# A change to a kernel

A Trainium2 kernel in raw Bass. Each change is traced through the code before it is run; then its result is given, and at the end why.

## The inputs

From the reference program:

~~~python
D_MODEL = 1024
BATCH = 1
SEQ = 256
DEPTH = 1
DEC_BATCH = 8
DEC_SEQ = 1
PAST_LEN = 2048
PAGE_SIZE = 128
HEAD_DIM = 64
ATT_HEADS = 8
ATT_W = ATT_HEADS * HEAD_DIM
MEM_HEADS = 4
MEM_W = MEM_HEADS * HEAD_DIM
CONV_W = D_MODEL // 4
MIX_W = ATT_W + CONV_W + MEM_W
PROJ_W = 3 * ATT_W + MEM_W + 3 * CONV_W
N_MEM = 256
CONV_K = 3
MOBA_BLOCK = 256
MOBA_TOPK = 3
Q_BLOCK = 128
N_EXPERTS = 32
TOP_K = 4
D_FF = D_MODEL
SWIGLU_LIMIT = 7.0
SWIGLU_ALPHA = 1.702
EXPERT_BLOCK = 128
LN_EPS = 1e-5
DN_ALPHA = (2 * DEPTH) ** 0.25
DN_BETA = (8 * DEPTH) ** -0.25
kernel_name = 'moba_shortconv_memxattn_moe_step'
~~~

The reference program's inputs, by name, type and shape:

~~~text
x_prompt: float32 [1, 256, 1024]
x_sample: float32 [8, 1, 1024]
cache_k: float32 [1, 160, 128, 8, 64]
cache_v: float32 [1, 160, 128, 8, 64]
cache_mem_k: float32 [1, 8, 256, 4, 64]
cache_mem_v: float32 [1, 8, 256, 4, 64]
state_conv: float32 [1, 8, 2, 256]
page_table: int32 [8, 16]
mem_prompt: float32 [1, 256, 1024]
w_in: float32 [1, 1024, 2560]
w_mem_kv: float32 [1, 1024, 512]
w_conv: float32 [1, 3, 256]
g_mix: float32 [1, 1024]
w_out: float32 [1, 1024, 1024]
ln1_g: float32 [1, 1024]
ln1_b: float32 [1, 1024]
w_router: float32 [1, 1024, 32]
b_router: float32 [1, 32]
w_gate_up: float32 [1, 32, 1024, 2048]
b_gate_up: float32 [1, 32, 2048]
w_down: float32 [1, 32, 1024, 1024]
b_down: float32 [1, 32, 1024]
ln2_g: float32 [1, 1024]
ln2_b: float32 [1, 1024]
~~~

## The kernel

This version passes the check below. Parts that the changes do not touch are left out, as marked.

~~~python
from contextlib import ExitStack
import concourse.bass as bass
from concourse import mybir
ALU = mybir.AluOpType
ACT = mybir.ActivationFunctionType
AX = mybir.AxisListType
F32 = mybir.dt.float32
BF16 = mybir.dt.bfloat16
I32 = mybir.dt.int32
U32 = mybir.dt.uint32
BIG = 1.0e30
PARTS = 128
# ... lines 13 to 19 left out
def layer_kernel(nc, x_prompt, x_sample, cache_k, cache_v, cache_mem_k, cache_mem_v, state_conv, page_table,
# ... lines 21 to 24 left out
    D = x_prompt.shape[2]
    NP = x_prompt.shape[1]
    NS = x_sample.shape[0]
    T = NP + NS
    KC = D // PARTS
# ... lines 30 to 32 left out
    AW = HEADS * HD
    MW = MHEADS * HD
    NMEM = mem_prompt.shape[1]
    PAGES = page_table.shape[1]
# ... lines 37 to 40 left out
    PC = w_in.shape[2] // PARTS
    E = w_router.shape[2]
    FF = w_down.shape[2]
    TOPK = 4
    SLOTS = 32
    PAIR = 2 * SLOTS
# ... lines 47 to 50 left out
    HALF = D // 2
    QUARTER = D // 4
    DK = FF // (2 * PARTS)
    STAGED = 3
    QSCALE = HD ** -0.5
    ALPHA = 2.0 ** 0.25
# ... lines 57 to 65 left out
    with ctx:
# ... lines 67 to 71 left out
        gate_up_w = sb("gate_up_w", [PARTS, KC, 2 * FF])
        down_w = sb("down_w", [PARTS, KC, D])
        RA = sb("pages_a", [PARTS, PAGES * AW])
        RB = sb("pages_b", [PARTS, PAGES * AW + AW])
        ring = [RA, RB[:, 0:PAGES * AW]]
        x_rows = sb("x_rows", [PARTS, 3, D])
# ... lines 78 to 90 left out
        bank = [ctx.enter_context(nc.psum_tensor(f"bank{i}", [PARTS, 512], F32))[:, :] for i in range(8)]
        used = {"c": 0, "s": 0}
        def const(n, rows=PARTS):
# ... lines 94 to 97 left out
        def scratch(n, rows=PARTS):
# ... lines 99 to 107 left out
        at = PC * T
        at_scores = at
        scores = down_flat[:, at:at + PAGES * ROWS].rearrange("p (g r) -> p g r", g=PAGES)
        at += PAGES * ROWS
        mem_cols = down_flat[:, at:at + 4 * NMEM].rearrange("p (j t) -> p j t", j=4)
        stage = down_flat[:, at:at + 4 * NMEM]
        at += 4 * NMEM
        q_new = down_flat[0:NS, at:at + AW]
        at += AW
        qm_new = down_flat[0:NS, at:at + MW]
        at += MW
        assert at <= KC * D
        head_slope_eye = gate_up_w[:, 0, 0:HEADS * PARTS // 2].bitcast(BF16).rearrange("p (h c) -> p h c", h=HEADS)
        squares = gate_up_w[:, 0, :].rearrange("p (j t) -> p j t", j=KC)
        ln_gained = gate_up_w[:, 0, D:2 * D]
        ln1_gain, ln1_bias = gate_up_w[:, 1, 0:D], gate_up_w[:, 1, D:2 * D]
        k_new, v_new = gate_up_w[0:NS, 2, 0:AW], gate_up_w[0:NS, 2, AW:2 * AW]
        mem_v = down_flat[:, D:5 * D].rearrange("p (b g c) -> p b g c", b=NS, g=2)
        mem_k_homes = (work[:, 0:2 * AW], work[:, 4 * AW:6 * AW], down_flat[:, 0:D], stage)
        mem_k = [home.rearrange("p (b g c) -> p b g c", b=2, g=2) for home in mem_k_homes]
        mem_masked = gate_up_w[:, 2, 3 * AW:4 * AW].rearrange("p (q c) -> p q c", q=2)
        logits = gate_up_w[0:ROWS, 3, 0:PAST]
        w_o = gate_up_w[:, 4:8, :].rearrange("p s (u n) -> p (s u) n", u=2)
        mem_rows = work[:, 0:2 * D].rearrange("p (c d) -> p c d", c=2)
        mem_x = work[:, 2 * D:2 * D + KC * NMEM].rearrange("p (k t) -> p k t", k=KC)
# ... lines 133 to 137 left out
        q_wide = [gate_up_w[:, 1, 0:AW], gate_up_w[:, 3, 0:AW], RB[:, PAGES * AW:PAGES * AW + AW], gate_up_w[:, 4, 0:AW]]
# ... lines 139 to 142 left out
        bias_left = gate_up_w[0:3 * E, 3, :]
        bias_up = work[0:3 * E, 0:FF].bitcast(BF16)
        last_rows = gate_up_w[:, 3, 0:D]
        bias_down = last_rows[PAIR:PAIR + E]
        ln2_gain, ln2_bias = RA[:, 6 * D:7 * D], RA[:, 7 * D:8 * D]
        staged = RA[:, 0:STAGED * 2 * FF].rearrange("p (k n) -> p k n", k=STAGED)
        assert STAGED * 2 * FF <= 6 * D
        rb = {"n": 0}
        def part_b(n, rows=PARTS):
# ... lines 152 to 155 left out
        xg = part_b(HALF)
        xg_t = part_b(HALF).rearrange("p (j h s) -> p j h s", j=4, h=2)
        gate_v, up_v, sig_v, hid = part_b(QUARTER), part_b(QUARTER), part_b(QUARTER), part_b(QUARTER)
        hid_t = part_b(2 * PARTS).rearrange("p (r g s) -> p r g s", r=2, g=GROUPS)
        quad_rows = part_b(D)
        slot_hot = part_b(3 * PAIR).rearrange("p (c s) -> p c s", c=3)
        slot_weight_t, last_weight_t = part_b(T), part_b(T)
        expert_weight_t = last_weight_t[PAIR:PAIR + E]
        sums_room = part_b(KC * T)
        expert_sum = sums_room.rearrange("p (j t) -> p j t", j=KC)
        x_left = sums_room[:, 0:D]
        table_room = part_b(2 * TOPK * T)
        token_slots, token_weights = (table_room[:, a * TOPK * T:(a + 1) * TOPK * T].rearrange("p (t k) -> p t k", k=TOPK)
                                      for a in range(2))
        assert ENTRIES * E <= 2 * TOPK * T
# ... lines 171 to 173 left out
        pick_room = work[:, 6 * AW:6 * AW + TOPK * T]
        weight_parts = pick_room.rearrange("p (t k) -> p t k", k=TOPK)
        weight_hot = pick_room[:, 0:3 * TOPK * E].rearrange("p (c k e) -> p c k e", c=3, k=TOPK)
        slot_eq = pick_room[:, 0:3 * TOPK * PAIR].rearrange("p (c s k) -> p c s k", c=3, k=TOPK)
        onehot = work[:, 4 * AW:4 * AW + 3 * TOPK * E].rearrange("p (c k e) -> p c k e", c=3, k=TOPK)
        slot_hot_b = slot_hot.rearrange("p c s -> p (c s)")[:, 0:3 * PAIR // 2].bitcast(BF16).rearrange("p (c s) -> p c s", c=3)
        wide_cols = x_cols.rearrange("p k t -> p (k t)")
        x_pieces = [[wide_cols[:, 0:HALF], wide_cols[:, 2 * HALF:3 * HALF], work[:, D:D + HALF]],
                    [wide_cols[:, HALF:2 * HALF], wide_cols[:, 3 * HALF:4 * HALF], work[:, D + HALF:2 * D]],
                    [work[:, 5 * AW:5 * AW + HALF], sums_room[:, D:D + HALF], sums_room[:, D + HALF:2 * D]]]
# ... lines 184 to 190 stand in the diff
        ident = const(PARTS)
        ones = const(PARTS)
        tri = const(PARTS)
        ones_b, tri_b = const(PARTS // 2).bitcast(BF16), const(PARTS // 2).bitcast(BF16)
        dist = const(PARTS).bitcast(BF16)
        eps = const(1)
# ... lines 197 to 238 left out
        ln_s = scratch(3 * 8).rearrange("p (c i) -> p c i", c=3)
# ... lines 240 to 253 left out
        slot_id = scratch(PAIR)
# ... lines 255 to 258 left out
        conv_rows = gate_up_w[0:CONV_ROWS, 2, 2 * AW:2 * AW + 2 * PARTS]
# ... lines 260 to 270 left out
        router_in, ln2_in, bias_in = sem("router_in"), sem("ln2_in"), sem("bias_in")
        down_bias_in = sem("down_bias_in")
        sum_ready, sum_added = sem("token_columns_ready"), sem("token_columns_added")
        sums_zeroed, moe_ready, pieces_ready = sem("sums_zeroed"), sem("moe_rows_ready"), sem("bias_pieces")
# ... lines 275 to 311 left out
        rows_stored, conv_stored, y_ready = sem("key_value_rows_stored"), sem("conv_stored"), sem("y_ready")
        out_done, fin_sq, fin_rt = sem("outputs_stored"), sem("final_squares"), sem("final_root")
        gained, inv_ready, own_kept = sem("final_rows_gained"), sem("unit_inverse_sums"), sem("own_score_kept")
        rows_split = sem("token_rows_split")
        final_weight_ready = sem("final_weights")
        final_low_copied, final_high_copied = sem("final_low_rows_copied"), sem("final_high_rows_copied")
        page_f_ready, page_spread = sem("page_numbers"), sem("page_numbers_spread")
        lgt_ready, lgt_copied = sem("logit_parts"), sem("logit_parts_copied")
        sum_rows_ready = sem("logit_sum_rows")
        inverse_ready, prompt_logits_read = sem("sample_rms_inverse"), sem("prompt_logits_read")
        ring_in = [[sem("ring_a_low_in"), sem("ring_a_high_in")], [sem("ring_b_low_in"), sem("ring_b_high_in")]]
# ... lines 323 to 328 stand in the diff
                 [("mkv", j) for j in range(4)] + [("proj", CK + j) for j in range(8)] +
                 [("proj", CM + j) for j in range(4)] + [("qms", 0)] +
                 [("kr", 0), ("kr", 1), ("vr", 0), ("vr", 1), ("ks", 0), ("vs", 0), ("mr", 0), ("mr", 1)])
        tile_no = {t: i for i, t in enumerate(tiles)}
        SPREAD_AFTER = {("qs", 0): (0, 1), ("mkv", 0): (2,), ("mkv", 3): (3,), ("proj", CK + 2): (4,), ("proj", CV): (5,),
# ... lines 334 to 360 left out
        def ln_square(c):
            return gate_up_w[:, 0, 0:D]
        block = ctx.enter_context(nc.Block())
        @block.sync
        def _(sp):
            sp.dma_start(x_rows[:, 0:2, :], x_prompt[0].rearrange("(c p) d -> p c d", p=PARTS)).then_inc(x_in, 16)
            sp.dma_start(x_rows[0:NS, 2, :], x_sample[:, 0, :]).then_inc(x_in, 16)
# ... lines 368 to 381 left out
            sp.dma_start(ln1_gain, ln1_g[0][None, :].broadcast_to([PARTS, D])).then_inc(ln1_in, 16)
            sp.dma_start(ln1_bias, ln1_b[0][None, :].broadcast_to([PARTS, D])).then_inc(ln1_in, 16)
# ... lines 384 to 399 left out
            for part in range(2):
                sp.wait_ge(ring_in[(NS - 1) % 2][part], ring_total(NS - 1))
            sp.dma_start(ln2_gain, ln2_g[0][None, :].broadcast_to([PARTS, D])).then_inc(ln2_in, 16)
            sp.dma_start(ln2_bias, ln2_b[0][None, :].broadcast_to([PARTS, D])).then_inc(ln2_in, 16)
            sp.wait_ge(pieces_ready, 3)
            def load_gate_up(*tiles_k):
                for k in tiles_k:
                    sp.dma_start(gate_up_w[:, k, :], gu_k[0, :, k, :]).then_inc(gu_in[k], 16)
# ... lines 408 to 411 left out
            load_down(*range(at_scores // (2 * D)))
# ... lines 413 to 415 left out
            load_down(*range(at_scores // (2 * D), DK))
# ... lines 417 to 422 left out
            load_gate_up(0, 1)
            sp.wait_ge(table_ready, 1)
            def load_expert(e, first):
                last = sp.value_load(last_block[0:1, bass.ds(e - 1, 1)], min_val=0, max_val=MAX_BLOCKS - 1)
                for k in range(first, KC):
# ... lines 428 to 453 stand in the diff
        def _(pe):
            def tile_wait(i):
                if i >= 4:
                    pe.wait_ge(tile_copied, i - 3)
            def copied(t):
# ... lines 459 to 466 left out
            def row_pick(b):
                return ident[0:NS, b:b + 1].broadcast_to([NS, PARTS])
# ... lines 469 to 471 left out
            pe.matmul(bank[7][:, 0:NS], page_hot, page_nos, start=True, stop=True).then_inc(page_spread, 1)
            for i, (kind, n) in enumerate(tiles):
                out = bank[i % 4]
                tile_wait(i)
                if kind == "small":
                    if n == 0:
                        pe.wait_ge(smalls_in, 48)
                        last = pe.transpose(out[:, 0:KC], stage[0:KC, 0:PARTS], ident[0:KC, 0:KC])
                    elif n == 1:
                        for j in range(2):
                            last = pe.transpose(out[:, j * 3:j * 3 + 3], stage[0:3, 256 + j * 128:384 + j * 128], ident[0:3, 0:3])
                    else:
                        for j in range(2):
                            last = pe.transpose(out[:, j * 16:j * 16 + 16], stage[0:16, 512 + j * 128:640 + j * 128],
                                                ident[0:16, 0:16])
                elif kind == "xt":
                    pe.wait_ge(x_in, 32)
                    for c in range(3):
                        rows = PARTS if c < 2 else NS
                        last = pe.transpose(out[:, c * PARTS:c * PARTS + rows],
                                            x_rows[0:rows, c, n * PARTS:(n + 1) * PARTS], ident[0:rows, 0:rows])
                elif kind == "proj":
                    pe.wait_ge(w_q_in if n < CK else w_k_in if n < CV else w_v_in if n < CM else w_m_in if n < CC else w_ch_in, 16)
                    copied(("xt", KC - 1))
                    for k in range(KC):
                        w = w_in_a[:, k, n * PARTS:(n + 1) * PARTS] if n < 16 else \
                            w_in_b[:, k, (n - 16) * PARTS:(n - 15) * PARTS]
                        last = pe.matmul(out[:, 0:T], w, x_cols[:, k, :], start=(k == 0), stop=(k == KC - 1))
                elif kind == "mt":
                    pe.wait_ge(mem_in, 16)
                    for c in range(2):
                        last = pe.transpose(out[:, c * PARTS:(c + 1) * PARTS],
                                            mem_rows[:, c, n * PARTS:(n + 1) * PARTS], ident[:, :])
# ... lines 505 to 510 left out
                elif kind in ("qs", "ks", "vs", "qms"):
                    first, chunks = {"qs": (CQ, 4), "ks": (CK, 4), "vs": (CV, 4), "qms": (CM, 2)}[kind]
                    copied(("proj", first + chunks - 1))
                    for j in range(chunks):
                        last = pe.transpose(out[0:NS, j * PARTS:(j + 1) * PARTS], p_cols[:, first + j, NP:T], ident[:, :])
                else:
                    copied(("mkv", 3))
                    for j in range(4):
                        src = mem_cols[:, j, n * PARTS:(n + 1) * PARTS] if kind == "mr" else \
                            p_cols[:, (CK if kind == "kr" else CV) + j, n * PARTS:(n + 1) * PARTS]
                        last = pe.transpose(out[:, j * PARTS:(j + 1) * PARTS], src, ident[:, :])
# ... lines 522 to 525 left out
            def hold_clock(n, out, cols=512):
                for _ in range(n):
                    pe.matmul(out[:, 0:cols], ident, ident.unsqueeze(1).broadcast_to([PARTS, cols // PARTS, PARTS]),
# ... lines 529 to 685 left out
            for b in range(NS):
                out = bank[6 + b % 2]
                cols = slice(32 * (b // 4), 32 * (b // 4) + 32)
# ... lines 689 to 701 left out
                for grp in range(4):
                    part = slice(grp * PARTS, (grp + 1) * PARTS)
# ... lines 704 to 745 left out
            for half in range(2):
                pe.wait_ge(parts_copied, half + 1)
# ... lines 748 to 810 left out
            def gate_up_tile(e, side, k):
                pe.wait_ge(gu_in[k], e * 16 + 16)
# ... lines 813 to 832 left out
            def turn_hidden(n):
                pe.wait_ge(hd_ready, n + 1)
                for r in range(2):
                    last = pe.transpose(p_hid_t[:, r * PARTS:(r + 1) * PARTS],
                                        hid.rearrange("p (c r) -> p r c", r=2)[:, r, :], ident[:, :])
                last.then_inc(hdt_ready, 1)
            def turn_expert_weights():
                pe.wait_ge(tokens_ready, 1)
                pe.wait_ge(sums_zeroed, 1)
                for c in range(3):
                    rows = PARTS if c < 2 else NS
                    last = pe.matmul(bank[5][PAIR:PAIR + E, c * PARTS:c * PARTS + rows], expert_weight[0:rows, c, :],
                                     ident[0:rows, 0:rows], start=True, stop=True)
                last.then_inc(tokens_spread, 1)
            def down(n, e):
                pe.wait_ge(hdt_copied, n + 1)
                pe.wait_ge(dn_copied, 2 * n + 2)
                for k in range(DK):
                    pe.wait_ge(dn_in[k], e * 16 + 16)
                    for h in range(2):
                        for r in range(2):
                            at_row = h * PAIR + r * SLOTS
                            last = pe.matmul(p_down[at_row:at_row + SLOTS, :], hid_t[:, r, k, :],
                                             down_rows[:, k, r, h * HALF:(h + 1) * HALF],
                                             start=(k == 0), stop=(k == DK - 1))
                    last.then_inc(dn_used, 1)
            def add_quad(quad, d):
                pe.wait_ge(weight_ready, quad + 1)
                for u in range(KC):
# ... lines 862 to 864 left out
                    pe.matmul(bank[5 + u % 3][:, 0:T], quad_rows[:, u * PARTS:(u + 1) * PARTS], slot_weight_t,
# ... lines 866 to 879 left out
            def blocks_from(group, at):
                j, side = BLOCK_ORDER[at]
                q = group * 2 + j
                i, d = group * 4 + (2 * j + 2 - side), group * 4 + (2 * j + 1 - side)
                with pe.If(i < count):
# ... lines 885 to 903 left out
                    if at + 1 < len(BLOCK_ORDER):
                        blocks_from(group, at + 1)
                with pe.Else():
                    pass
            with pe.Fori(0, MAX_BLOCKS // 4) as group:
# ... lines 909 to 948 stand in the diff
                act.dma_start(page_of[:, :], page_table.rearrange("b g -> g b")).then_inc(pages_in, 16)
            act.dma_start(stage[0:KC, 0:PARTS], g_mix[0].rearrange("(j p) -> j p", p=PARTS)).then_inc(smalls_in, 16)
            act.dma_start(stage[0:3, 256:512], w_conv[0]).then_inc(smalls_in, 16)
            act.dma_start(stage[0:2 * NS, 512:768], state_conv[0].rearrange("b r c -> (b r) c")).then_inc(smalls_in, 16)
            for i, (kind, n) in enumerate(tiles):
                src = bank[i % 4]
                act.wait_ge(tile_ready, i + 1)
                scale = 1.0
# ... lines 957 to 959 left out
                elif kind == "xt":
                    dst, src = x_cols[:, n, :], src[:, 0:T]
                elif kind == "proj":
                    dst, src = p_cols[:, n, :], src[:, 0:T]
                    if n < CK or CM <= n < CB:
                        scale = QSCALE
# ... lines 966 to 975 left out
                act.activation(dst, src, ACT.Copy, scale=scale).then_inc(tile_copied, 1)
# ... lines 977 to 982 left out
            act.dma_start(conv_sample[0, :, 0, :], state_conv[0, :, 1, :]).then_inc(out_done, 16)
# ... lines 984 to 991 left out
            for i in range(NU + 2):
                if 1 <= i <= NU:
                    n = i - 1
                    act.wait_ge(inv_ready, n + 1)
                    for c, (a, z) in enumerate(spans(units[n][0])):
                        last = act.activation(probs[:, n % 2, a:z], probs[:, n % 2, a:z], ACT.Copy, scale=row_inv[:, n % 2, c:c + 1])
                    last.then_inc(norm_done, 1)
                if i < NU:
# ... lines 1000 to 1002 left out
                    for c, (a, z) in enumerate(spans(units[i][0])):
                        act.activation(probs[:, i % 2, a:z], bank[i % 2][:, a:z], ACT.Exp, bias=neg_max[:, i % 2, c:c + 1],
                                       accum_out=row_sum[:, i % 2, c:c + 1]).then_inc(exp_done, 1)
# ... lines 1006 to 1021 left out
            def layernorm_root(n, rows, c):
                act.wait_ge(res_ready, n)
                act.activation(ln_square(c)[0:rows], x_rows[0:rows, c, :], ACT.Square, bias=ln_s[0:rows, c, 2:3],
                               accum_out=ln_s[0:rows, c, 3:4]).then_inc(var_ready, 1)
# ... lines 1026 to 1031 left out
            act.activation(logits, logits, ACT.Exp, bias=stat[:, 2:3], accum_out=stat[:, 3:4]).then_inc(sm_exp, 1)
            act.activation(stat[:, 4:5], own, ACT.Exp, bias=stat[:, 2:3]).then_inc(sm_exp, 1)
# ... lines 1034 to 1043 left out
            for c in range(2):
                rows_c = slice(c * PARTS, (c + 1) * PARTS)
                act.activation(rms_p[:, 0, rows_c], bank[5][:, rows_c], ACT.Sqrt, bias=eps, scale=1.0 / AW)
                act.activation(rms_p[:, 1:3, rows_c], bank[4][:, :].rearrange("p (s t) -> p s t", s=2)[:, :, rows_c], ACT.Sqrt,
                               bias=eps, scale=1.0 / MW).then_inc(rt_ready, 1)
# ... lines 1049 to 1057 left out
            act.activation(mem_probs, bank[4][0:MROWS, 0:NMEM], ACT.Exp, bias=mstat[:, 0:1],
                           accum_out=mstat[:, 1:2]).then_inc(mm_exp, 1)
# ... lines 1060 to 1078 left out
            act.activation(o_cols[:, OMEM:OMEM + 2, NP:T], bank[5][:, 256:256 + 2 * NS].rearrange("p (j b) -> p j b", j=2),
                           ACT.Copy).then_inc(oc_copied, 1)
            act.wait_ge(ss_ready, 2)
            act.activation(rms_s[0:HD], bank[5][0:HD, 256:257], ACT.Sqrt, bias=eps[0:HD], scale=1.0 / AW)
            act.activation(rms_s[HD:PARTS], bank[5][HD:PARTS, 256:257], ACT.Sqrt, bias=eps[HD:PARTS], scale=1.0 / MW)\
               .then_inc(rt_ready, 1)
            for half in range(2):
                act.wait_ge(parts_ready, half + 1)
                act.wait_ge(inverse_ready, 1)
                act.activation(sample_parts[:, half, :], bank[half][:, :], ACT.Copy, scale=rms_s).then_inc(parts_copied, 1)
            layernorm_root(3, NS, 2)
            for i in range(2):
                act.wait_ge(x1t_ready, 5 + i)
                act.activation(o_cols[:, 4 * i:4 * i + 4, NP:T],
# ... lines 1093 to 1108 left out
            def keep_spread():
                for n in range(2 * TOPK):
                    act.wait_ge(tokens_spread, n + 1)
                    act.activation((token_slots, token_weights)[n // TOPK][:, :, n % TOPK], bank[6 + n % 2][:, 0:T], ACT.Copy)\
# ... lines 1113 to 1116 left out
            def keep_down_part(n):
                act.wait_ge(dn_used, n * DK + DK)
                for h in range(2):
                    act.activation(down_part[h * PAIR:h * PAIR + SLOTS, :], bank[1][h * PAIR + SLOTS:(h + 1) * PAIR, :], ACT.Copy)\
                       .then_inc(down_part_kept, 1)
            def sigmoid(n):
                act.wait_ge(g_ready, n + 1)
                act.activation(sig_v, gate_v, ACT.Sigmoid, scale=SW_ALPHA).then_inc(sg_ready, 1)
# ... lines 1125 to 1133 left out
            act.activation(expert_weight_t, bank[5][PAIR:PAIR + E, 0:T], ACT.Copy).then_inc(spread_kept, 1)
            def blocks_from(group, at):
                j, side = BLOCK_ORDER[at]
                q = group * 2 + j
                i, d = group * 4 + (2 * j + 2 - side), group * 4 + (2 * j + 1 - side)
                with act.If(i < count):
# ... lines 1140 to 1147 left out
                    if at + 1 < len(BLOCK_ORDER):
                        blocks_from(group, at + 1)
                with act.Else():
                    pass
            with act.Fori(0, MAX_BLOCKS // 4) as group:
                blocks_from(group, 0)
            copy_hidden(last_no)
# ... lines 1155 to 1168 stand in the diff
                pool.wait_ge(pool_n.sem, pool_n.on(instruction))
            def iota(dst, pattern, base=0, cm=0):
                return pool.iota(dst, pattern, base=base, channel_multiplier=cm, allow_small_or_imprecise_dtypes=True)
            step(pool.memset(ident, 0.0))
            pool.affine_select(ident, ident, [[-1, PARTS]], ALU.not_equal, 1.0, base=0, channel_multiplier=1)\
                .then_inc(consts_made, 1)
# ... lines 1175 to 1185 left out
            pool.memset(eps, EPS)
# ... lines 1187 to 1197 left out
            iota(slot_id, [[1, PAIR]]).then_inc(const_ready, 1)
# ... lines 1199 to 1202 left out
            def load_part(rows, b, half, part):
                width = PAGES * AW // 2
                pool.indirect_dma_start(ring[half][:, part * width:(part + 1) * width], None, rows,
                                        bass.IndirectOffsetOnAxis(ap=page_row[:, 2 * b + part:2 * b + part + 1], axis=0),
                                        bounds_check=2 * NPHYS * (PARTS // PAGES) - 1).then_inc(ring_in[half][part], 16)
            def load_keys(b, part):
                before = max((i for i in range(b) if K_HALF[i] == K_HALF[b]), default=None)
                if b == 2:
                    pool.wait_ge(tile_ready, tile_no[(("proj", CH + 1), ("mkv", 3))[part]] + 1)
                elif before is not None and part == 0:
# ... lines 1213 to 1215 left out
                load_part(rows_k, b, K_HALF[b], part)
            def load_values(b, part):
                if b < 2 and part == 0:
# ... lines 1219 to 1221 left out
                else:
                    pool.wait_ge(unit_read, 2 * (b - 2) + part + 1)
                load_part(rows_v, b, b % 2, part)
            def multiply_back(b, q):
# ... lines 1226 to 1228 left out
                pool.tensor_tensor(pages, pages, q_wide[b % 4].unsqueeze(1).broadcast_to([PARTS, 4, AW]), ALU.mult)\
# ... lines 1230 to 1237 left out
            for h in range(HEADS):
                last = pool.tensor_scalar(head_slope_eye[:, h, :], ident, -2.0 ** (-8.0 * (h + 1) / HEADS), None, ALU.mult)
# ... lines 1240 to 1290 left out
            def load_router():
                pool.wait_ge(mem_scored, 2)
                pool.dma_start(w_r, w_router[0].rearrange("(p k) e -> p k e", p=PARTS)).then_inc(router_in, 16)
                pool.dma_start(br_row, b_router[0][None, :].broadcast_to([PARTS, E])).then_inc(router_in, 16)
# ... lines 1295 to 1318 left out
            with pool.Fori(2, E) as e:
                last = pool.value_load(last_block[0:1, bass.ds(e - 1, 1)], min_val=0, max_val=MAX_BLOCKS - 1)
                for k in range(STAGED):
                    pool.wait_ge(stage_in[k], e * 16 + (STAGE_IN - 16))
                    pool.wait_ge(gu_used, last * KC + (k + 1))
                    pool.tensor_copy(gate_up_w[:, k, :], staged[:, k, :]).then_inc(gu_in[k], 16)
        @block.vector
        def _(dve):
            def step(instruction):
                dve.wait_ge(dve_n.sem, dve_n.on(instruction))
# ... lines 1329 to 1340 left out
            dve.wait_ge(page_spread, 1)
# ... lines 1342 to 1373 left out
            def unit_visit(i):
                if 1 <= i <= NU:
# ... lines 1376 to 1379 left out
                    dve.reciprocal(row_inv[:, n % 2, :], row_sum[:, n % 2, :]).then_inc(inv_ready, 1)
# ... lines 1381 to 1389 left out
            def own_scores():
# ... lines 1391 to 1394 left out
                dve.tensor_tensor(so_spread.rearrange("p (b h) -> p b h", b=NS), delta8.rearrange("p (b h) -> p b h", b=NS),
                                  so.unsqueeze(1).broadcast_to([NS, NS, HEADS]), ALU.mult).then_inc(so_ready, 1)
# ... lines 1397 to 1468 left out
            def layernorm_center(c, banks, order):
# ... lines 1470 to 1472 left out
                for half in range(2):
                    cols = slice(half * HALF, (half + 1) * HALF)
                    step(dve.scalar_tensor_tensor(x[:, cols], x[:, cols], ALPHA, banks[half][0:rows, :], ALU.mult, ALU.add,
                                                  accum_out=s[:, half:half + 1]))
# ... lines 1477 to 1535 left out
            def memory_softmax():
                dve.wait_ge(mm_ready, 1)
                dve.tensor_reduce(mstat[:, 0:1], bank[4][0:MROWS, 0:NMEM], AX.X, ALU.max, negate=True).then_inc(mm_max, 1)
# ... lines 1539 to 1587 left out
            dve.tensor_tensor(sq_s, o_cols[:, :, T - 32:T], o_cols[:, :, T - 32:T], ALU.mult).then_inc(sq_ready, 1)
# ... lines 1589 to 1592 left out
            dve.reciprocal(rms_s, rms_s).then_inc(inverse_ready, 1)
            dve.wait_ge(pv_done, NS)
            dve.wait_ge(unit_read, 2 * NS)
            dve.memset(quad_rows, 0.0).then_inc(sums_zeroed, 1)
# ... lines 1597 to 1606 left out
            with nc.allow_low_precision(reason="zeros and ones"):
                dve.tensor_reduce(chosen, onehot.rearrange("p c k e -> p c e k"), AX.X, ALU.add).then_inc(ch_ready, 1)
# ... lines 1609 to 1626 left out
            def slots(n):
# ... lines 1628 to 1630 left out
                dve.tensor_tensor(slot_eq, slot_id.unsqueeze(1).unsqueeze(3).broadcast_to([PARTS, 3, PAIR, TOPK]),
                                  slot4.unsqueeze(2).broadcast_to([PARTS, 3, PAIR, TOPK]), ALU.is_equal).then_inc(step_a, 1)
                dve.wait_ge(step_a, n + 1)
                dve.tensor_scalar(slot_id, slot_id, float(PAIR), None, ALU.add).then_inc(step_b, 1)
                if isinstance(n, int) and n == 0:
                    dve.tensor_reduce(slot_hot, slot_eq, AX.X, ALU.add).then_inc(hot_ready, 1)
                else:
                    with nc.allow_low_precision(reason="zeros and ones"):
                        dve.tensor_reduce(slot_hot_b, slot_eq, AX.X, ALU.add).then_inc(hot_ready, 1)
            def pick_weights(weights, slots_of, parts):
                dve.scalar_tensor_tensor(weight_parts, token_slots, slots_of, token_weights, ALU.is_equal, ALU.mult)\
                   .then_inc(weights_picked, 1)
                dve.wait_ge(weights_picked, parts)
# ... lines 1644 to 1652 left out
            def slot_weights(quad):
                dve.wait_ge(rows_numbered, quad + 1)
                pick_weights(slot_weight_t, row_slots, quad + 1).then_inc(weight_ready, 1)
# ... lines 1656 to 1658 left out
            def final_weights():
# ... lines 1660 to 1662 left out
                dve.tensor_reduce(slot_weight_t, weight_parts, AX.X, ALU.add).then_inc(final_weight_ready, 1)
# ... lines 1664 to 1682 left out
            def hidden(n, side):
# ... lines 1684 to 1686 left out
                dve.tensor_scalar(up_v, gu[:, QUARTER:HALF], -LIMIT, LIMIT, ALU.max, ALU.min).then_inc(gu_read, 1)
# ... lines 1688 to 1700 left out
            step(dve.tensor_tensor(ends_cmp, block_iota.unsqueeze(2).broadcast_to([1, bi, E]),
                                   ends[0:1].unsqueeze(1).broadcast_to([1, bi, E]), ALU.is_ge))
            step(dve.tensor_reduce(block_ef, ends_cmp, AX.X, ALU.add))
# ... lines 1704 to 1712 left out
            step(dve.tensor_reduce(w4s, w4, AX.X, ALU.add))
            step(dve.reciprocal(w4s, w4s))
            step(dve.tensor_tensor(w4, w4, w4s.unsqueeze(2).broadcast_to([PARTS, 3, TOPK]), ALU.mult))
            step(dve.tensor_tensor(weight_hot, onehot, w4.unsqueeze(3).broadcast_to([PARTS, 3, TOPK, E]), ALU.mult))
            dve.tensor_reduce(expert_weight, weight_hot.rearrange("p c k e -> p c e k"), AX.X, ALU.add).then_inc(tokens_ready, 1)
# ... lines 1718 to 1727 left out
            def blocks_from(group, at):
                j, side = BLOCK_ORDER[at]
                q = group * 2 + j
                i = group * 4 + (2 * j + 2 - side)
                with dve.If(i < count):
# ... lines 1733 to 1743 left out
                    hidden(i, side)
                    if at + 1 < len(BLOCK_ORDER):
                        blocks_from(group, at + 1)
                with dve.Else():
                    pass
# ... lines 1749 to 1783 stand in the diff
def kernel(**inputs):
    import numpy as np
    import concourse.bacc as bacc
    from concourse.bass_utils import run_bass_kernel_spmd
    nc = bacc.Bacc("TRN2", target_bir_lowering=False, num_devices=1)
# ... lines 1789 to 1802 left out
~~~

## The check

Each version is built for the chip and then run in the instruction-level simulator with its race detector on. The run must end, and the outputs must be finite and agree with the reference within bounds. A version can fail by a data race, a semaphore race, a deadlock, NaN or inf, wrong values, a read of memory that it has not written, or a refusal by the build. The simulator fills memory that was never written with NaN and refuses most reads of bytes that still belong to an earlier tile.

## Change 1, to the kernel above

~~~diff
--- before.py
+++ after.py
@@ -184,7 +184,12 @@
         x_pieces = [[piece.bitcast(BF16) for piece in chunk] for chunk in x_pieces]
         PACKED = 2 * 32 + NS
         sample_packed = x_pieces[2][0][0:PACKED]
-        final = ((bank[6], bank[7]), (bank[0], bank[4]), (bank[2], bank[3]))
+        final = ((bank[6], bank[7]), (bank[0], bank[4]))
+        final_sample = bank[2][:, 0:D // 4]
+        sample_sum = bank[5][:, 0:2]
+        tail_x, tail_gain, tail_bias, tail_gained = (RA[:, 3 * D + i * (D // 4):3 * D + (i + 1) * (D // 4)] for i in range(4))
+        tail_square = RA[:, 4 * D:4 * D + D // 4]
+        same_row = RA[:, 4 * D + D // 4:4 * D + D // 4 + 32]
         down_tiles = down_flat.rearrange("p (k n) -> p k n", k=DK)
         down_part = work[:, 4 * AW:5 * AW]
         down_rows = down_flat.rearrange("p (k r n) -> p k r n", k=DK, r=2)
@@ -323,6 +328,8 @@
         gu_in = [sem(f"gate_up_in{k}") for k in range(KC)]
         stage_in, STAGE_IN = (w_q_in, w_k_in, w_v_in)[0:STAGED], 16
         dn_in = [sem(f"down_in{k}") for k in range(DK)]
+        sample_sums, SUMS_AT = page_spread, 1
+        tail_in, TAIL_IN = ln2_in, 32
         dve_n, pool_n = Counter(sem("dve_step")), Counter(sem("pool_step"))
         tiles = ([("small", i) for i in range(3)] + [("xt", k) for k in range(KC)] + [("proj", CQ + j) for j in range(4)] +
                  [("qs", 0)] + [("proj", CC + j) for j in range(4)] + [("mt", k) for k in range(KC)] +
@@ -428,26 +435,46 @@
                     sp.wait_ge(gu_used, last * KC + (k + 1))
                     sp.dma_start(gate_up_w[:, k, :],
                                  gu_k[bass.ds(e, 1), :, k, :].rearrange("a p n -> (a p) n")).then_inc(gu_in[k], 16)
+                return last
+            def load_expert_down(e, last):
                 for k in range(DK):
                     sp.wait_ge(dn_used, last * DK + (k + 1))
                     sp.dma_start(down_tiles[:, k, :],
                                  dn_k[bass.ds(e, 1), :, k, :].rearrange("a p n -> (a p) n")).then_inc(dn_in[k], 16)
-            load_expert(1, 0)
-            with sp.Fori(2, E) as e:
+            def load_staged(e):
                 for k in range(STAGED):
                     sp.wait_ge(gu_in[k], e * 16)
                     sp.dma_start(staged[:, k, :],
                                  gu_k[bass.ds(e, 1), :, k, :].rearrange("a p n -> (a p) n")).then_inc(stage_in[k], 16)
-                load_expert(e, STAGED)
+            load_expert_down(1, load_expert(1, 0))
+            with sp.Fori(2, E - 1) as e:
+                load_staged(e)
+                load_expert_down(e, load_expert(e, STAGED))
+            load_staged(E - 1)
+            last = load_expert(E - 1, STAGED)
+            for k in range(STAGED):
+                sp.wait_ge(gu_in[k], E * 16)
+            for g in range(4):
+                rows, cols = slice(g * 32, g * 32 + 32), slice(g * (D // 4), (g + 1) * (D // 4))
+                sp.dma_start(tail_x[g * 32:g * 32 + 32 - NS], x_rows[PARTS - 32 + NS:PARTS, 1, cols]).then_inc(tail_in, 16)
+                sp.dma_start(tail_x[g * 32 + 32 - NS:g * 32 + 32], x_rows[0:NS, 2, cols]).then_inc(tail_in, 16)
+                sp.dma_start(tail_gain[rows], ln2_g[0][None, cols].broadcast_to([32, D // 4])).then_inc(tail_in, 16)
+                sp.dma_start(tail_bias[rows], ln2_b[0][None, cols].broadcast_to([32, D // 4])).then_inc(tail_in, 16)
+            load_expert_down(E - 1, last)
             last_no = sp.value_load(n_blocks[0:1, 1:2], min_val=E - 1, max_val=MAX_BLOCKS - 1)
             sp.wait_ge(gu_used, last_no * KC + 4)
             sp.dma_start(bias_down, b_down[0]).then_inc(down_bias_in, 16)
-            for c in range(2):
-                sp.wait_ge(y_ready, c + 1)
-                sp.dma_start(y_prompt[0, c * PARTS:(c + 1) * PARTS, :], x_rows[:, c, :]).then_inc(out_done, 16)
-            sp.wait_ge(y_ready, 3)
-            sp.dma_start(y_sample[:, 0, :], x_rows[0:NS, 2, :]).then_inc(out_done, 16)
-            sp.wait_ge(out_done, 16 * 4)
+            sp.wait_ge(y_ready, 1)
+            sp.dma_start(y_prompt[0, 0:PARTS, :], x_rows[:, 0, :]).then_inc(out_done, 16)
+            sp.wait_ge(y_ready, 2)
+            for g in range(4):
+                sp.dma_start(y_sample[:, 0, g * (D // 4):(g + 1) * (D // 4)], tail_x[g * 32 + 32 - NS:g * 32 + 32, :])\
+                  .then_inc(out_done, 16)
+            for half in range(2):
+                cols = slice(half * HALF, (half + 1) * HALF)
+                sp.wait_ge(y_ready, 3 + half)
+                sp.dma_start(y_prompt[0, PARTS:2 * PARTS, cols], x_rows[:, 1, cols]).then_inc(out_done, 16)
+            sp.wait_ge(out_done, 16 * 8)
             sp.wait_ge(rows_stored, 16 * 6)
             sp.wait_ge(conv_stored, 16 * 2)
         @block.tensor
@@ -909,40 +936,50 @@
                 blocks_from(group, 0)
             pe.wait_ge(sum_added, sums_made + 8)
             def turn_sums(c, h):
-                rows = PARTS if c < 2 else NS
                 for t in range(4):
-                    pe.matmul(final[c][h][0:rows, t * PARTS:(t + 1) * PARTS],
-                              expert_sum[:, 4 * h + t, c * PARTS:c * PARTS + rows], ident[:, :], start=(t == 0), stop=False)
-            def add_quad_left(c):
-                rows = PARTS if c < 2 else NS
-                pe.wait_ge(final_weight_ready, 1)
-                for h in range(2):
-                    pe.matmul(final[c][h][0:rows, :], slot_weight_t[:, c * PARTS:c * PARTS + rows],
-                              quad_rows[:, h * HALF:(h + 1) * HALF], start=False, stop=False)
-            def add_last(c):
-                rows = PARTS if c < 2 else NS
-                for h in range(2):
-                    if c == 0:
-                        pe.wait_ge((final_low_copied, final_high_copied)[h], 1)
-                    last = pe.matmul(final[c][h][0:rows, :], last_weight_t[0:PAIR + E, c * PARTS:c * PARTS + rows],
-                                     last_rows[0:PAIR + E, h * HALF:(h + 1) * HALF], start=False, stop=True)
+                    pe.matmul(final[c][h][:, t * PARTS:(t + 1) * PARTS],
+                              expert_sum[:, 4 * h + t, c * PARTS:(c + 1) * PARTS], ident[:, :], start=(t == 0), stop=False)
+            def add_left_and_last(c, h):
+                pe.matmul(final[c][h][:, :], slot_weight_t[:, c * PARTS:(c + 1) * PARTS],
+                          quad_rows[:, h * HALF:(h + 1) * HALF], start=False, stop=False)
+                if c == 0:
+                    pe.wait_ge((final_low_copied, final_high_copied)[h], 1)
+                pe.matmul(final[c][h][:, :], last_weight_t[0:PAIR + E, c * PARTS:(c + 1) * PARTS],
+                          last_rows[0:PAIR + E, h * HALF:(h + 1) * HALF], start=False, stop=True).then_inc(moe_ready, 1)
+            def add_sample():
+                for t in range(2):
+                    for g in range(4):
+                        pe.matmul(final_sample[g * 32:g * 32 + 32, t * PARTS:(t + 1) * PARTS], expert_sum[:, 2 * g + t, T - 32:T],
+                                  ident[:, :], start=(t == 0), stop=False)
+                for g in range(4):
+                    pe.matmul(final_sample[g * 32:g * 32 + 32, :], slot_weight_t[:, T - 32:T],
+                              quad_rows[:, g * (D // 4):(g + 1) * (D // 4)], start=False, stop=False)
+                for g in range(4):
+                    last = pe.matmul(final_sample[g * 32:g * 32 + 32, :], last_weight_t[0:PAIR + E, T - 32:T],
+                                     last_rows[0:PAIR + E, g * (D // 4):(g + 1) * (D // 4)], start=False, stop=True)
                 last.then_inc(moe_ready, 1)
+            def sum_groups_of(i, column):
+                for g in range(4):
+                    last = pe.matmul(sample_sum[g * 32:g * 32 + 32, i:i + 1], same_row, column, start=True, stop=True)
+                last.then_inc(sample_sums, 1)
             turn_sums(0, 0)
             turn_sums(0, 1)
             turn_hidden(last_no)
             turn_sums(1, 0)
             turn_sums(1, 1)
             down(last_no, E - 1)
-            add_quad_left(0)
+            pe.wait_ge(final_weight_ready, 1)
             pe.wait_ge(down_bias_in, 16)
             pe.wait_ge(spread_kept, 1 + 2 * TOPK)
-            add_last(0)
-            add_quad_left(1)
-            add_last(1)
-            turn_sums(2, 0)
-            turn_sums(2, 1)
-            add_quad_left(2)
-            add_last(2)
+            add_left_and_last(0, 0)
+            add_left_and_last(0, 1)
+            add_sample()
+            add_left_and_last(1, 0)
+            pe.wait_ge(fin_sq, 2)
+            sum_groups_of(0, ln_s[:, 2, 0:1])
+            add_left_and_last(1, 1)
+            pe.wait_ge(fin_rt, 3)
+            sum_groups_of(1, ln_s[:, 2, 3:4])
         @block.scalar
         def _(act):
             with nc.allow_non_contiguous_dma(reason="page numbers, turned"):
@@ -1155,14 +1192,19 @@
             act.activation(ln_s[:, 0, 4:5], eps, ACT.Sqrt)
             act.wait_ge(dn_used, last_no * DK + DK)
             act.activation(last_rows[0:PAIR, 0:HALF], bank[1][0:PAIR, :], ACT.Copy).then_inc(final_low_copied, 1)
-            for c in range(3):
-                rows = PARTS if c < 2 else NS
-                act.wait_ge(fin_sq, c + 1)
-                act.activation(gate_up_w[0:rows, c, 0:D], x_rows[0:rows, c, :], ACT.Square, bias=ln_s[0:rows, c, 2:3],
-                               accum_out=ln_s[0:rows, c, 3:4]).then_inc(fin_rt, 1)
-                act.wait_ge(fin_rt, 2 * c + 1)
-                act.activation(ln_s[0:rows, c, 4:5], ln_s[0:rows, c, 3:4], ACT.Sqrt, bias=eps[0:rows], scale=1.0 / D)\
-                   .then_inc(fin_rt, 1)
+            def final_root(c, at):
+                act.activation(gate_up_w[:, c, 0:D], x_rows[:, c, :], ACT.Square, bias=ln_s[:, c, 2:3],
+                               accum_out=ln_s[:, c, 3:4]).then_inc(fin_rt, 1)
+                act.wait_ge(fin_rt, at)
+                act.activation(ln_s[:, c, 4:5], ln_s[:, c, 3:4], ACT.Sqrt, bias=eps, scale=1.0 / D).then_inc(fin_rt, 1)
+            act.wait_ge(fin_sq, 1)
+            final_root(0, 1)
+            act.wait_ge(fin_sq, 3)
+            act.activation(tail_square, tail_x, ACT.Square, bias=ln_s[:, 2, 2:3], accum_out=ln_s[:, 2, 3:4]).then_inc(fin_rt, 1)
+            act.wait_ge(sample_sums, SUMS_AT + 2)
+            act.activation(ln_s[:, 2, 4:5], sample_sum[:, 1:2], ACT.Sqrt, bias=eps, scale=1.0 / D).then_inc(fin_rt, 1)
+            act.wait_ge(fin_sq, 4)
+            final_root(1, 5)
         @block.gpsimd
         def _(pool):
             def step(instruction):
@@ -1749,35 +1791,56 @@
             with dve.Fori(0, MAX_BLOCKS // 4) as group:
                 blocks_from(group, 0)
             final_weights()
-            dve.wait_ge(ln2_in, 32)
+            for k in range(STAGED):
+                dve.wait_ge(gu_in[k], E * 16)
+            step(dve.tensor_reduce(same_row, ident.rearrange("p (g m) -> p m g", g=4), AX.X, ALU.add))
+            dve.wait_ge(tail_in, TAIL_IN + 16 * 16)
             dve.wait_ge(dn_used, last_no * DK + DK)
             dve.tensor_copy(last_rows[0:PAIR, HALF:D], bank[1][PAIR:PARTS, :]).then_inc(final_high_copied, 1)
             def center(c):
-                rows = PARTS if c < 2 else NS
-                x, s = x_rows[0:rows, c, :], ln_s[0:rows, c]
-                dve.wait_ge(moe_ready, c + 1)
+                x, s = x_rows[:, c, :], ln_s[:, c]
                 for half in range(2):
                     cols = slice(half * HALF, (half + 1) * HALF)
-                    step(dve.scalar_tensor_tensor(x[:, cols], x[:, cols], ALPHA, final[c][half][0:rows, :], ALU.mult,
+                    dve.wait_ge(moe_ready, 3 * c + half + 1)
+                    step(dve.scalar_tensor_tensor(x[:, cols], x[:, cols], ALPHA, final[c][half][:, :], ALU.mult,
                                                   ALU.add, accum_out=s[:, half:half + 1]))
                 step(dve.tensor_scalar(s[:, 2:3], s[:, 0:1], s[:, 1:2], -1.0 / D, ALU.add, ALU.mult))
                 dve.sem_inc(fin_sq, 1)
             def gain(c):
-                rows = PARTS if c < 2 else NS
-                dve.scalar_tensor_tensor(gate_up_w[0:rows, c, D:2 * D], x_rows[0:rows, c, :], ln_s[0:rows, c, 2:3],
-                                         ln2_gain[0:rows], ALU.add, ALU.mult).then_inc(gained, 1)
-            def finish(c):
-                rows = PARTS if c < 2 else NS
-                x, s = x_rows[0:rows, c, :], ln_s[0:rows, c]
-                dve.wait_ge(fin_rt, 2 * c + 2)
-                dve.wait_ge(gained, c + 1)
+                dve.scalar_tensor_tensor(gate_up_w[:, c, D:2 * D], x_rows[:, c, :], ln_s[:, c, 2:3],
+                                         ln2_gain, ALU.add, ALU.mult).then_inc(gained, 1)
+            def finish(c, root_at, gained_at, parts):
+                x, s = x_rows[:, c, :], ln_s[:, c]
+                dve.wait_ge(fin_rt, root_at)
+                dve.wait_ge(gained, gained_at)
                 step(dve.reciprocal(s[:, 5:6], s[:, 4:5]))
-                dve.scalar_tensor_tensor(x, gate_up_w[0:rows, c, D:2 * D], s[:, 5:6], ln2_bias[0:rows], ALU.mult, ALU.add)\
-                   .then_inc(y_ready, 1)
-            for c in range(3):
-                center(c)
-                gain(c)
-                finish(c)
+                for part in range(parts):
+                    cols = slice(part * (D // parts), (part + 1) * (D // parts))
+                    dve.scalar_tensor_tensor(x[:, cols], gate_up_w[:, c, D + cols.start:D + cols.stop], s[:, 5:6],
+                                             ln2_bias[:, cols], ALU.mult, ALU.add).then_inc(y_ready, 1)
+            def center_sample():
+                dve.wait_ge(moe_ready, 3)
+                dve.scalar_tensor_tensor(tail_x, tail_x, ALPHA, final_sample, ALU.mult, ALU.add,
+                                         accum_out=ln_s[:, 2, 0:1]).then_inc(fin_sq, 1)
+            def mean_sample():
+                dve.wait_ge(sample_sums, SUMS_AT + 1)
+                dve.tensor_scalar(ln_s[:, 2, 2:3], sample_sum[:, 0:1], -1.0 / D, None, ALU.mult).then_inc(fin_sq, 1)
+            def finish_sample():
+                s = ln_s[:, 2]
+                dve.scalar_tensor_tensor(tail_gained, tail_x, s[:, 2:3], tail_gain, ALU.add, ALU.mult).then_inc(gained, 1)
+                dve.wait_ge(fin_rt, 4)
+                step(dve.reciprocal(s[:, 5:6], s[:, 4:5]))
+                dve.wait_ge(gained, 2)
+                dve.scalar_tensor_tensor(tail_x, tail_gained, s[:, 5:6], tail_bias, ALU.mult, ALU.add).then_inc(y_ready, 1)
+            center(0)
+            gain(0)
+            center_sample()
+            finish(0, 2, 1, 1)
+            mean_sample()
+            center(1)
+            finish_sample()
+            gain(1)
+            finish(1, 6, 3, 2)
 _INS = ['x_prompt', 'x_sample', 'cache_k', 'cache_v', 'cache_mem_k', 'cache_mem_v', 'state_conv', 'page_table',
         'mem_prompt', 'w_in', 'w_mem_kv', 'w_conv', 'g_mix', 'w_out', 'ln1_g', 'ln1_b', 'w_router', 'b_router',
         'w_gate_up', 'b_gate_up', 'w_down', 'b_down', 'ln2_g', 'ln2_b']
~~~

### Trace

1. The hunks, in the diff's order.
 - Names: `final` loses its third pair (banks 2, 3). `final_sample` is bank 2 columns 0:256 and `sample_sum` is bank 5 columns 0:2. Six views are cut from RA: the tail views at 3D to 4D, `tail_square` at 4D:4D+256, `same_row` the next 32 columns.
 - Semaphores: `sample_sums` is `page_spread` with base 1; `tail_in` is `ln2_in` with base 32.
 - SP: `load_expert` is split, the loop stops at E-2, and expert 31 is unrolled with 16 tail DMAs. Output waits and `out_done` change.
 - PE: the end becomes five `moe_ready` groups plus two sets of N=1 sums.
 - ACT: `final_root` for c = 0 and 1, with a sample square and root between.
 - DVE: builds `same_row`, then center, gain and finish with sample versions interleaved.

2. SP loop. D=1024, E=32, KC=8, DK=4, STAGED=3. `Fori(2, E - 1)` runs e=2..30, then e=31 runs by hand: `load_staged(31)`, `load_expert(31, 3)`, tail, `load_expert_down(31, last)`. `last` is expert 30's last block, as in the old body. Each gate-up, staged and down tile is loaded once per expert. Closed.

3. Does `sp.wait_ge(gu_in[k], E * 16)` hang? gu_in gets 16 for expert 0, 16 for expert 1, then 16 per Pool copy for e=2..31: 32*16=512, exactly E*16. Pool's e=31 copy needs `stage_in[k]` at 31*16 (16 from the early weight load, 30 staged loads), already issued, and `gu_used` at last*8+k+1. SP has itself passed last*8+8. No down tile of expert 31 is needed for those, so the wait ends before the delayed down loads.

4. Do the RA views overwrite live bytes? `staged` is RA 0:6D; k=1 is 2D:4D, k=2 is 4D:6D. The tail DMAs write 3D:3D+768 after all three Pool copies of e=31. `same_row` is written by DVE after its own `gu_in` waits at 512. `ln2_gain` and `ln2_bias` lie at 6D:8D. The views total five times 256 plus 32 columns, inside RA and disjoint.

5. Tail sources. For each g, partitions g*32..+23 get x_rows rows 104..127 of chunk 1 and +24..+31 get the 8 sample rows, columns g*256..+255. These are tokens 232..263, i.e. T-32..T with T=264. All 32 rows of each group are written. SP passed `table_ready` before, which follows routing and therefore the first layernorm. The next writer of chunk 1 is `center(1)`, after DVE's wait on `tail_in`.

6. `tail_in` count: two ln2 loads give 32; four DMAs times four groups give 256; the wait is 32+256=288, the total of all 18. The Trainium skill warns that intermediate values of a shared DMA semaphore prove nothing; the printed wait is on the full total. It also covers ln2 gain and bias.

7. `same_row`: `ident.rearrange("p (g m) -> p m g", g=4)` reduced over g gives 1 where p mod 32 = m, shape [128, 32], fp32. `step` completes it before `final_high_copied`, which PE waits for in `add_left_and_last(0, 1)` before using `same_row`.

8. Sample matmuls. `expert_sum[:, 2 * g + t, T - 32:T]` gives M=32 and N=128 at columns t*128, meaning model columns g*256+t*128: the layout of `tail_x`. Outputs start at 0, 32, 64, 96, legal column tiles. Does one start destroy another group? The skill's PSUM page has first_mm clear bits for one bank and the written quadrants. Each g has its own quadrant; t=0 clears, t=1 overwrites on clear bits, later products add on set bits. The second and third products use K=128 and K=96, with both halves of `last_rows` ready since both copy semaphores were waited. `down_bias_in`, `spread_kept` and `final_weight_ready` precede.

9. Is bank 2 still being read, now that it is written earlier? Whether it holds hidden or gate-up data is in left-out lines. The old write had no added consumer wait beyond the two copy semaphores and the earlier waits, all of which still come first, including `down(last_no, E - 1)` and its `hdt_copied`. Bank 5's previous readers are covered by `sum_added` (the quad sums) and `spread_kept` (expert weights). Closed.

10. Bank collisions. At moe_ready=1 DVE reads bank 6 while PE writes 7, then 2. At 4 DVE reads 0 while PE writes 4. Bank 5: the first sum writes column 0, DVE reads it in `mean_sample` and raises fin_sq to 3, ACT squares and raises fin_rt to 3, and only then does PE write column 1. ACT reads column 1 after sample_sums=3. The second start clears bits, not data.

11. Counts. moe_ready: (0,0)=1, (0,1)=2, sample=3, (1,0)=4, (1,1)=5; `3 * c + half + 1` gives 1, 2, 4, 5, and the sample waits 3. fin_sq: center(0)=1, center_sample=2, mean_sample=3, center(1)=4. fin_rt: 1, 2, sample square 3, sample root 4, then 5, 6; waits are 2, 4, 6 on DVE and 3 on PE. gained: 1, 2, 3. sample_sums: 1 old, then 2, 3. Increments of each of these come from one engine in order. Every wait names its own increment.

12. Is there a cycle? DVE: center(0), gain(0), center_sample need moe 1..3, free of DVE's tail beyond the copies. finish(0) needs fin_rt 2, from fin_sq 1. mean_sample needs PE's first sums, which need fin_sq 2, already issued. center(1) needs moe 5, right after those sums. ACT after fin_sq 3 makes fin_rt 3, PE makes sums 3, ACT makes fin_rt 4, so finish_sample goes on. ACT then waits fin_sq 4, raised by center(1) before finish_sample. The chain ends at fin_rt 6.

13. Same-engine hazards on DVE. `finish_sample` reads `tail_x` from center_sample: completed, since sample_sums=2 came after PE saw fin_sq 2. It reads `s[:, 2:3]` from mean_sample with no direct wait. The skill says a statistic read by the very next op is stale and that a semaphore or one intervening op removes it. Between them center(1) issues three instructions, each followed by a `step` wait, and the VectorE queue is strict FIFO, so mean_sample is done. `tail_gained` is covered by gained>=2, the reciprocal by `step`. The last write of `tail_x` follows ACT's read through fin_rt 4 and DVE's own read through gained 2.

14. Arithmetic. The matmul with `same_row` sums accumulators of partitions m, 32+m, 64+m, 96+m into all four groups: the full sum over 1024 columns. Mean is -sum/D, the square uses it as bias, the root uses 1/D and eps. Gain and bias slices use group g's columns. The operands are [128,1] fp32; DVE and ACT each read one PSUM input. N=1 matmul columns are fully written by accumulators over 128 partitions.

15. Outputs. y_ready: finish(0)=1, sample=2, halves 3, 4. SP stores from x_rows 0, `tail_x[g*32+24:g*32+32]`, then halves. out_done: one `conv_sample` DMA, 1+4+2 stores, 8*16. In `finish(1, 6, 3, 2)` both halves write x after ACT's square and gain have ended.

16. No fault was found. The riskiest access is the tail DMA write into `staged` bytes, closed by `sp.wait_ge(gu_in[k], E * 16)`; next is the unwaited mean, closed by center(1)'s `step` waits. The remaining risk lies in left-out bank assignments and builder checks. The forecast is that the version passes.

Verdict before the run: it passes the check (chance of passing: 87 in 100).

### Result

The version passed the check. It also gave the right result on a Trainium2 chip.

## Why change 1 passed

A near version failed with a semaphore race:

~~~text
SemaphoreRace: SP (I-388) waits for semaphore $221 outputs_stored >= 112, which can be met by Activation (I-2345) (incremented it to 16), SP (I-376) (incremented it to 32), SP (I-378) (incremented it to 48), SP (I-379) (incremented it to 64), SP (I-380) (incremented it to 80), SP (I-381) (incremented it to 96), SP (I-383) (incremented it to 112) and also by SP (I-376) (incremented it to 32), SP (I-378) (incremented it to 48), SP (I-379) (incremented it to 64), SP (I-380) (incremented it to 80), SP (I-381) (incremented it to 96), SP (I-383) (incremented it to 112), SP (I-385) (incremented it to 128): on hardware the wait may pass after either.
~~~

From that version to this one:

~~~diff
--- before.py
+++ after.py
@@ -475,5 +475,5 @@
                 sp.wait_ge(y_ready, 3 + half)
                 sp.dma_start(y_prompt[0, PARTS:2 * PARTS, cols], x_rows[:, 1, cols]).then_inc(out_done, 16)
-            sp.wait_ge(out_done, 16 * 7)
+            sp.wait_ge(out_done, 16 * 8)
             sp.wait_ge(rows_stored, 16 * 6)
             sp.wait_ge(conv_stored, 16 * 2)
~~~

The place most easily broken is the final drain of the output stores. The change replaces three SP stores with seven: one for `y_prompt[0, 0:PARTS, :]`, four for `y_sample` and two column halves. With the `conv_sample` store, queued on ACT, that makes eight DMAs on `out_done`, each adding 16, so 128. The line `sp.wait_ge(out_done, 16 * 8)` names that total and can be met only when all eight have landed.

The near version differs only in `16 * 7`. Its message says that `outputs_stored >= 112` can be met by Activation (I-2345) plus six SP stores, or by seven SP stores ending at I-385 with 128. One store could then be outstanding when the wait passes. The rule behind the message is that, where DMAs each add 16 to one semaphore, an increment which a `wait_ge` does not count must be ordered after the wait or after the increments that it counts; the Trainium skill's DMA page agrees, since a shared count short of the full total does not say which data landed.

The reuse of `staged` bytes for the tail is guarded in the same hunk of the change: `sp.wait_ge(gu_in[k], E * 16)` needs 512, reached only with Pool's copy for expert 31. The tail's own wait, `TAIL_IN + 16 * 16`, is 288, the total of 18 DMAs.

The trace in hindsight. Step 15 decided it: one `conv_sample` DMA and 1+4+2 stores make 8, and 8*16 is the 128 waited for, the count on which the near version failed. Steps 3 and 4 closed the reuse of RA.



Step 9 rested on left-out lines for earlier use of bank 2, and step 5 on the unprinted order behind `table_ready`. The clean run, with the race detector on, settles both doubts for the simulator; the chip run shows a right result, not the absence of every race.

To carry over. When a change splits output stores that share one completion semaphore, recount every DMA on it, including those from another engine, and check that the final wait equals the full total.
